# A change to a kernel

A Trainium2 kernel in raw Bass. Each change is traced through the code before it is run; then its result is given, and at the end why.

## The inputs

From the reference program:

~~~python
D_MODEL = 1024
BATCH = 1
SEQ = 1024
DEPTH = 1
CHUNK = 64
NORM_EPS = 1e-6
HG_HEADS = 4
HG_DK = 128
HG_DV = 128
HG_KEY = HG_HEADS * HG_DK
HG_VAL = HG_HEADS * HG_DV
GLA_HEADS = 4
GLA_DK = 64
GLA_DV = 128
GLA_KEY = GLA_HEADS * GLA_DK
GLA_VAL = GLA_HEADS * GLA_DV
GLA_RANK = 16
GLA_TAU = 16.0
ML_HEADS = 4
ML_DK = 64
ML_DV = 128
ML_KEY = ML_HEADS * ML_DK
ML_VAL = ML_HEADS * ML_DV
CONV_K = 4
D_MIX = HG_VAL + GLA_VAL + ML_VAL
SEGMENTS = (
    ("hg_q", HG_KEY), ("hg_f", HG_KEY), ("hg_i", HG_VAL), ("hg_z", HG_VAL),
    ("gla_q", GLA_KEY), ("gla_k", GLA_KEY), ("gla_v", GLA_VAL), ("gla_a", GLA_RANK), ("gla_z", GLA_VAL),
    ("ml_q", ML_KEY), ("ml_k", ML_KEY), ("ml_v", ML_VAL), ("ml_i", ML_HEADS), ("ml_f", ML_HEADS),
    ("ml_o", ML_VAL), ("ml_z", ML_VAL),
)
N_IN = (3 * HG_KEY + HG_VAL) - HG_KEY + HG_VAL + (2 * GLA_KEY + 2 * GLA_VAL + GLA_RANK) + (2 * ML_KEY + 3 * ML_VAL + 2 * ML_HEADS)
_first_inputs = first_inputs
RET_HEADS = 4
def setup_inputs(seed=0):
    out = dict(first_inputs(seed))
    for name, value in second_inputs(seed + 1).items():
        if name != "x":
            out[name + "_2"] = value
    for name, value in third_inputs(seed + 2).items():
        if name != "x":
            out[name + "_3"] = value
    return out
def setup_inputs(seed=0):
    import zlib
    import numpy as np
    out = dict(_drawn_inputs(seed))
    spreads = {}
    factors = {}
    for name, (base, spread) in spreads.items():
        noise = np.random.default_rng([zlib.crc32(name.encode()), seed]).standard_normal(out[name].shape)
        drawn = base * np.exp(spread * noise) if base else spread * noise
        out[name] = jnp.asarray(drawn.astype(out[name].dtype))
    for name, factor in factors.items():
        out[name] = (out[name] * factor).astype(out[name].dtype)
    return out
~~~

## The kernel

This version passes the check below. Parts that the changes do not touch are left out, as marked.

~~~python
from contextlib import ExitStack
import numpy as np
import concourse.bass as bass
from concourse import mybir
from concourse.alu_op_type import AluOpType as ALU
ACT = mybir.ActivationFunctionType
F32 = mybir.dt.float32
F32R = mybir.dt.float32r
U32 = mybir.dt.uint32
P = 128
T = 1024
D = 1024
KD = D // P
C = 128
NCH = T // C
# ... lines 16 to 74 left out
class TokenScales:
    def __init__(self, core, st, g1, g2, x, parked, park):
        self.core, self.g1, self.g2, self.x, self.parked, self.park = core, g1, g2, x, parked, park
        self.acc, self.sq = st.sb("acc", [P, 2, T]), st.sb("sq", [P, 2, T])
# ... lines 79 to 81 left out
        self.gains_step, self.squared, self.summed, self.totalled, self.var_step, self.var_ready, self.rooted = (
            st.sem(n) for n in ("gains_step", "squared", "summed", "totalled", "var_step", "var_ready", "rooted"))
# ... lines 84 to 87 left out
        core = self.core
# ... lines 89 to 94 left out
    def square(self, act, e, added):
# ... lines 96 to 99 left out
        act.activation(dst, self.x[:, e, :], ACT.Square).then_inc(self.squared, 1)
    def sum(self, dve, e):
        g, sq, acc = self.core.gains[:, 0, e:e + 1], self.sq[:, e % 2, :], self.acc
        dve.wait_ge(self.squared, e + 1)
# ... lines 104 to 106 left out
        else:
            dve.wait_ge(self.summed, e)
            dve.tensor_tensor(acc[:, 0, :], acc[:, 0, :], sq, ALU.add)
            dve.scalar_tensor_tensor(acc[:, 1, :], sq, g, acc[:, 1, :], ALU.mult, ALU.add).then_inc(self.summed, 1)
    def add_up(self, pe):
# ... lines 112 to 117 left out
        pe.wait_ge(self.squared, KD)
# ... lines 119 to 135 left out
def norm_and_first_tile(core, name, x, halves, stream, out, parked, loads=()):
    ring = 4
    with Stage(core.nc, name) as st:
# ... lines 139 to 142 left out
        cut = (even_cut, odd_cut)
        def cut_h(eng, k):
            eng.wait_ge(rounded, k + 1)
            eng.tensor_tensor(halves[1][:, k, :], h[:, k % ring, :], halves[0][:, k, :], ALU.subtract).then_inc(cut[k % 2], 1)
# ... lines 147 to 175 left out
        def _(dve):
            spread_tokens(dve, diag[:, :, :], core.ident[:, :], core.scales[:, 1, :]).then_inc(spread_ready, 1)
            dve.wait_ge(spread_done, 1)
            for k in range(KD):
                if k >= ring:
                    dve.wait_ge(cut[k % 2], (k - ring) // 2 + 1)
# ... lines 182 to 187 left out
        self.core, self.x, self.gain, self.diag, self.scale = core, x, gain, st.sb("diag", [P, NCH, C]), pair(core, 2)
# ... lines 189 to 193 left out
        for half in range(2):
# ... lines 195 to 235 left out
def rms_norm(core, name, src, gain, dst, eps=NORM_EPS, park=None, halves=None, stream=None, loads=()):
    with Stage(core.nc, name) as st:
        sq, acc = st.sb("sq", [P, 2, T]), st.sb("acc", [P, T])
        std, diag = st.sb("std", [P, NCH]), st.sb("diag", [P, NCH, C])
        (squared, added, summed, rooted, inverted, spread_ready, spread_done, normed, parked, rounded, cut, side_loaded) = (
            st.sem(n) for n in ("squared", "added", "summed", "rooted", "inverted", "spread_ready",
# ... lines 242 to 245 left out
        def _(sp):
# ... lines 247 to 251 left out
            if park is not None:
                for k in range(KD):
                    sp.dma_start(park[k * P:(k + 1) * P, :], src[:, k, :]).then_inc(parked, 16)
# ... lines 255 to 262 left out
        def _(act):
            act.activation(acc[:, :], src[:, 0, :], ACT.Square).then_inc(squared, 1)
            for k in range(1, KD):
                if k >= 3:
                    act.wait_ge(added, k - 2)
                act.activation(sq[:, k % 2, :], src[:, k, :], ACT.Square).then_inc(squared, 1)
            act.wait_ge(summed, 1)
            act.activation(std[:, :], total, ACT.Sqrt, bias=core.const(eps)).then_inc(rooted, 1)
            if halves:
                for k in range(KD):
                    act.wait_ge(normed, k + 1)
                    act.activation(halves[0][:, k, :], sq[:, k % 2, :], ACT.Copy).then_inc(rounded, 1)
# ... lines 275 to 286 left out
        def _(dve):
            for k in range(1, KD):
                dve.wait_ge(squared, k + 1)
                if k >= 2:
                    dve.wait_ge(added, k - 1)
                dve.tensor_tensor(acc[:, :], acc[:, :], sq[:, k % 2, :], ALU.add).then_inc(added, 1)
# ... lines 293 to 297 left out
            for k in range(KD + 1):
                if k < KD:
                    if halves and k >= 2:
                        dve.wait_ge(cut, k - 1)
                    dve.scalar_tensor_tensor(sq[:, k % 2, :] if halves else dst[:, k, :], src[:, k, :], core.col(gain, k),
                                             rstd, ALU.mult, ALU.mult).then_inc(normed, 1)
                if halves and k:
                    dve.wait_ge(rounded, k)
                    dve.tensor_tensor(halves[1][:, k - 1, :], sq[:, (k - 1) % 2, :], halves[0][:, k - 1, :],
                                      ALU.subtract).then_inc(cut, 1)
class Stream:
    RING = 2
    def __init__(self, st, wt, y_hi, y_lo):
# ... lines 311 to 314 left out
        self.rounded, self.cut, self.done, self.passed = (st.sem(n) for n in ("w_rounded", "w_cut", "w_done", "w_passed"))
    def load(self, sp, k, u=0, per=0):
        fixed = isinstance(u, int)
        if not fixed or k >= self.RING:
            sp.wait_ge(self.cut, u * per + (k + 1 - self.RING))
        at = (u * per + k) * P if fixed else sp.snap(u * (per * P) + k * P)
        src = self.wt[at:at + P, :] if fixed else self.wt[bass.ds(at, P), :]
        sp.dma_start(self.w[:, k % self.RING, :], src).then_inc(self.loaded[k % self.RING], 16)
    def cut_tile(self, pool, k, u=0, per=0):
        s = k % self.RING
        w, hi, lo = self.w[:, s, :], self.w_hi[:, s, :], self.w_lo[:, s, :]
        if not isinstance(u, int) or k >= self.RING:
            pool.wait_ge(self.done, u * (4 * per) + 4 * (k + 1 - self.RING))
# ... lines 328 to 330 left out
        pool.tensor_tensor(lo, w, hi, ALU.subtract).then_inc(self.cut, 1)
# ... lines 332 to 341 left out
        for half in range(2):
# ... lines 343 to 349 left out
    def multiply_part(self, pe, out, k, part, halves, y_cut=None):
        nk = KD // 2
        for n, (half, ky, t, w, y, start, stop) in enumerate(self.passes(k % self.RING, halves, nk, part)):
            if n == 0:
                pe.wait_ge(self.cut, k + 1)
# ... lines 355 to 357 left out
        ins.then_inc(self.done, 2)
    def multiply_two(self, pe, out, k, u, per, begin, end, halves, kept):
        todo = [(part, p) for part in range(2) for p in self.passes(k % self.RING, halves, KD // 2, part)]
        for n, (part, (half, _, t, w, y, start, stop)) in enumerate(todo):
            if not begin <= n < end:
                continue
            if n == 0:
                pe.wait_ge(self.cut, u * per + (k + 1))
# ... lines 366 to 368 left out
            if stop:
                ins.then_inc(self.done, 1)
    def multiply(self, pe, out, k, u=0, per=0, begin=0, end=48, free=None, y_cut=None, halves=None):
        for n, (half, ky, t, w, y, start, stop) in enumerate(self.passes(k % self.RING, halves or (self.y_hi, self.y_lo))):
            if not begin <= n < end:
                continue
            if n == 0:
                pe.wait_ge(self.cut, u * per + (k + 1))
# ... lines 377 to 384 left out
            if stop:
                ins.then_inc(self.done, 2)
        return ins
class Fill:
    def __init__(self, core, st, stream, pair_n, base, before, kinds, places, ring=2):
        self.core, self.stream, self.out, self.slots = core, stream, pair(core, pair_n), 2 * ring
# ... lines 391 to 401 left out
    def begin(self, act):
        for s in self.stored:
            act.sem_inc(s, 16)
    def keep(self, act, u, n):
        i, half, s = n // 2, n % 2, n % self.slots
# ... lines 407 to 409 left out
        wait_alone(act, self.stream.done, u * (4 * self.per) + (4 * (self.first + i) + 2 * half + 2), self.passed)
# ... lines 411 to 418 left out
    def end(self, act, units):
        for s in range(self.slots):
            act.wait_ge(self.stored[s], units * (32 * self.n // self.slots) + 16)
def joined_projection(core, name, stream, base, halves, gates, first, others, dst, back, gain):
    with Stage(core.nc, name) as st:
# ... lines 424 to 460 left out
        def _(dve):
            residual.spread(dve)
            for e in range(KD):
# ... lines 464 to 467 left out
                dve.wait_ge(stream.done, 4 * (base + e + 1))
# ... lines 469 to 510 left out
class LowerBound:
# ... lines 512 to 516 left out
    def begin(self, dve):
        dve.tensor_tensor(self.e[:, :], self.logits, self.logits, ALU.subtract).then_inc(self.shifted, 1)
# ... lines 519 to 528 left out
class Gates:
    H = 4
    def __init__(self, core, st, stream, w_a2, gl, rows_dram, room, scratch):
        self.core, self.stream, self.w_a2, self.gl, self.rows_dram = core, stream, w_a2, gl, rows_dram
# ... lines 533 to 555 left out
    def activate(self, act):
        core, step = self.core, Chain(act, self.act_step)
        act.wait_ge(self.stream.done, 4)
# ... lines 559 to 576 left out
    def combine(self, dve, freed):
        core, gl, H = self.core, self.gl, self.H
        step = Chain(dve, self.dve_step)
        dve.wait_ge(self.stream.done, 4)
# ... lines 581 to 607 left out
        for n in range(2):
            dve.wait_ge(self.gsoftened, n + 1)
            step(dve.tensor_tensor(gl[:, n, :], gl[:, n, :], self.gmag[:, n, :], ALU.subtract))
            step(dve.tensor_scalar(gl[:, n, :], gl[:, n, :], 1.0 / 16.0, None, ALU.mult))
def hg_branch(core, stream, d, gl, level_mask, fill_kinds, fill_places, parts, y, room):
# ... lines 613 to 618 left out
    with Stage(core.nc, "hg") as st:
# ... lines 620 to 625 left out
        ktok, sq, vT = qs[:, 0, :], qs[:, 1, :], att
        S = {n: st.sem(n) for n in (
            "mask_loaded", "evacuated", "unit_free", "qk_ready", "gate_ready", "log_ready", "expo_ready", "expd",
            "factors", "level_done", "att_kept", "v_turned", "v_kept", "keys_turned", "keys_kept", "update_done",
            "state_ready", "out_done", "squared", "mean_done", "rooted", "dve_step", "passed")}
        A, B = [pair(core, 0), pair(core, 1)], pair(core, 2)
# ... lines 632 to 635 left out
        def done(u, t):
# ... lines 637 to 648 left out
        def _(pe):
            gates.multiply(pe)
            with pe.Fori(0, units) as u:
# ... lines 652 to 658 left out
                pe.wait_ge(S["unit_free"], u + 1)
# ... lines 660 to 698 left out
                pe.wait_ge(S["squared"], u + 1)
                for half in range(2):
                    t = slice(half * 512, half * 512 + 512)
                    ins = pe.matmul(B[:, t], core.mean_p[:, :], sq[:, t], start=True, stop=True)
                ins.then_inc(S["mean_done"], 1)
                fill.advance(pe, u, *span["mean"])
        @block.scalar
        def _(act):
            fill.begin(act)
# ... lines 708 to 710 left out
            with act.Fori(0, units) as u:
                act.wait_ge(stream.done, done(u, 0))
                act.activation(b[:, :], A[1], ACT.Sigmoid, bias=core.col_at("hg_f", u)).then_inc(S["evacuated"], 1)
                act.wait_ge(stream.done, done(u, 1))
# ... lines 715 to 717 left out
                for e in range(LEVELS):
                    act.wait_ge(S["expo_ready"], u * NE + (e + 1))
                    act.activation(ex[:, e % 2, :], ex[:, e % 2, :], ACT.Exp).then_inc(S["expd"], 1)
                    if e == 0:
                        act.wait_ge(stream.done, done(u, 2))
                        act.activation(vT[:, :], A[1], ACT.Identity, bias=core.col_at("hg_i", u)) \
                            .then_inc(S["evacuated"], 1)
                        act.wait_ge(stream.done, done(u, 3))
# ... lines 726 to 740 left out
                act.activation(sq, A[0], ACT.Square).then_inc(S["squared"], 1)
                fill.keep_parts(act, u, *span["out"])
                act.wait_ge(S["mean_done"], u + 1)
# ... lines 744 to 746 left out
            fill.end(act, units)
        @block.vector
        def _(dve):
            steps = 2 + (NCH - 3) + 1 + 2
            bound.begin(dve)
            bound.finish(dve)
            gates.combine(dve, ((S["unit_free"], 1), (fill.kept, 2)))
# ... lines 754 to 756 left out
            def exponents(l):
# ... lines 758 to 760 left out
                ref = be[:, :, m - 1:m].to_broadcast([P, T // (2 * m), m])
                dve.tensor_tensor(ee, ref, be, ALU.subtract)
                dve.tensor_tensor(eo, bo, ref, ALU.subtract).then_inc(S["expo_ready"], 1)
            def keep(n, u):
                wait_alone(dve, S["level_done"], u * (LEVELS + 1) + (n + 1), S["passed"])
                src, dst = chunks(A[n % 2]), chunks(att[:, :])
                if n == 0:
                    ins = dve.tensor_tensor(dst, src, per_chunk(core.ident[:, :]), ALU.mult)
                else:
                    ins = dve.copy_predicated(dst, bits(level_mask[:, n - 1, :]), src)
                ins.then_inc(S["att_kept"], 1)
                dve.wait_ge(S["att_kept"], u * (LEVELS + 1) + (n + 1))
            with dve.Fori(0, units) as u:
# ... lines 774 to 796 left out
                last = chunks(b[:, :])[:, :, C - 1:C].to_broadcast([P, NCH, C])
                dve.tensor_tensor(chunks(ex[:, 0, :]), last, chunks(b[:, :]), ALU.subtract).then_inc(S["expo_ready"], 1)
# ... lines 799 to 814 left out
                dve.tensor_tensor(yo, yo, ks[:, 0, :], ALU.mult).then_inc(S["unit_free"], 1)
                step.ends(steps)
def gla_branch(core, stream, base, source, gl, level_mask, fill_kinds, fill_places, parts, y):
# ... lines 818 to 821 left out
    with Stage(core.nc, "gla") as st:
# ... lines 823 to 829 left out
        ktok, sq, vT = qs[:, 0, :], qs[:, 1, :], att
        S = {n: st.sem(n) for n in (
            "unit_free", "qk_ready", "expo_ready", "expd", "factors", "level_done", "att_kept", "v_turned", "v_kept",
            "keys_turned", "keys_kept", "update_done", "state_ready", "out_done", "squared", "mean_done", "rooted",
            "dve_step", "passed")}
        A, B = [pair(core, 0), pair(core, 1)], pair(core, 2)
# ... lines 836 to 839 left out
        def _(sp):
# ... lines 841 to 851 left out
            sp.wait_ge(S["unit_free"], 2)
# ... lines 853 to 859 left out
        def _(pe):
            with pe.Fori(0, units) as u:
                begin, end = span["start"]
                fill.advance(pe, u, begin, end // 2)
                pe.wait_ge(S["unit_free"], u + 1)
# ... lines 865 to 869 left out
                fill.advance(pe, u, end // 2, end)
# ... lines 871 to 907 left out
                for sub in range(nsub):
                    pe.wait_ge(S["squared"], u * nsub + (sub + 1))
                    if sub:
                        pe.wait_ge(S["rooted"], u * nsub + sub)
                    for half in range(2):
                        t = slice(half * 512, half * 512 + 512)
                        ins = pe.matmul(B[:, t], core.mean_p[:, :], sq[:, t], start=True, stop=True)
                    ins.then_inc(S["mean_done"], 1)
                    fill.advance(pe, u, *span[f"mean{sub}"])
        @block.scalar
        def _(act):
            fill.begin(act)
            act.sem_inc(fill.kept, 2)
            with act.Fori(0, units) as u:
# ... lines 922 to 937 left out
                for sub in range(nsub):
                    act.wait_ge(S["out_done"], u * nsub + (sub + 1))
                    if sub:
                        act.wait_ge(S["mean_done"], u * nsub + sub)
                    act.activation(sq, A[sub], ACT.Square).then_inc(S["squared"], 1)
# ... lines 943 to 947 left out
                act.wait_ge(S["mean_done"], u * nsub + nsub)
                act.activation(ks[:, nsub - 1, :], B, ACT.Sqrt, bias=core.const(NORM_EPS)).then_inc(S["rooted"], 1)
                fill.keep_parts(act, u, *span["mean1"])
            fill.end(act, units)
        @block.vector
        def _(dve):
            steps = 1 + (NCH - 3) + 1 + 3 * nsub - 1
            dve.memset(qs[:, :, :], 0.0)
            dve.memset(ks[:, :, :], 0.0).then_inc(S["unit_free"], 1)
            def exponents(l):
# ... lines 958 to 960 left out
                ref = be[:, :, m - 1:m].to_broadcast([P, T // (2 * m), m])
                dve.tensor_tensor(ee, ref, be, ALU.subtract)
                dve.tensor_tensor(eo, bo, ref, ALU.subtract).then_inc(S["expo_ready"], 1)
            def keep(n, u):
                wait_alone(dve, S["level_done"], u * (LEVELS + 1) + (n + 1), S["passed"])
                for sub in range(nsub):
                    src, dst = chunks(A[sub]), chunks(att[:, sub, :])
                    if n == 0:
                        ins = dve.tensor_tensor(dst, src, per_chunk(core.ident[:, :]), ALU.mult)
                    else:
                        ins = dve.copy_predicated(dst, bits(level_mask[:, n - 1, :]), src)
                ins.then_inc(S["att_kept"], 1)
                dve.wait_ge(S["att_kept"], u * (LEVELS + 1) + (n + 1))
            with dve.Fori(0, units) as u:
# ... lines 975 to 995 left out
                last = chunks(b[:, :])[:, :, C - 1:C].to_broadcast([P, NCH, C])
                dve.tensor_tensor(chunks(ex[:, 0, :]), last, chunks(b[:, :]), ALU.subtract).then_inc(S["expo_ready"], 1)
# ... lines 998 to 1019 left out
                ins.then_inc(S["unit_free"], 1)
                step.ends(steps)
def stream_projection(core, name, stream, base, y, back, dst, halves=None, border=None):
    with Stage(core.nc, name) as st:
# ... lines 1024 to 1029 left out
        def _(sp):
            for k in range(KD if back is not None else 0):
# ... lines 1032 to 1058 left out
        def _(dve):
            for k in range(KD):
                dve.wait_ge(y_rounded, k + 1)
                dve.tensor_tensor(halves[1][:, k, :], y[:, k, :], halves[0][:, k, :], ALU.subtract).then_inc(y_cut, 1)
            if back is not None:
# ... lines 1064 to 1066 left out
            for e in range(KD):
                if border and e:
                    scales.sum(dve, e - 1)
                dve.wait_ge(stream.done, 4 * (base + e + 1))
# ... lines 1071 to 1073 left out
def mlstm_branch(core, stream, base, source, rows_dram, x_park, y, x, y_ml):
# ... lines 1075 to 1079 left out
    with Stage(core.nc, "ml") as st:
# ... lines 1081 to 1091 left out
        sq, vT, ktok = brep, att, flat(state[:, :, :])
        S = {n: st.sem(n) for n in (
            "y_rounded", "y_cut", "unit_free", "columns_turned", "columns_kept", "conv_done", "silu_done", "qk_ready", "v_turned",
            "v_kept", "expo_ready", "expd", "prod_done", "att_ready", "keys_turned", "keys_kept", "update_done", "state_ready",
            "out_done", "gated", "den_read", "squared", "mean_done", "powered", "rooted", "diag_ready", "spread_done", "added", "dve_step")}
        A, B, F = [pair(core, 0), pair(core, 1)], pair(core, 2), pair(core, 3)
# ... lines 1098 to 1102 left out
        def _(sp):
            def tile(n):
                return source[n * P:(n + 1) * P, :]
            def inputs(u):
# ... lines 1107 to 1114 left out
                for sub in range(nsub):
                    h = u * nsub + sub
                    sp.dma_start(brep[:, sub, :], rows_dram[h:h + 1, :].to_broadcast([P, T])).then_inc(rows_loaded[u], 16)
                    sp.dma_start(qdec[rows(sub), :], rows_dram[4 * H + h:4 * H + h + 1, :].to_broadcast([64, T])) \
                        .then_inc(rows_loaded[u], 16)
                if u:
                    sp.wait_ge(S["unit_free"], u + 1)
# ... lines 1122 to 1136 left out
        def _(pool):
            for k in range(KD):
                pool.wait_ge(S["y_rounded"], k + 1)
                pool.tensor_tensor(stream.y_lo[:, k, :], y[:, k, :], stream.y_hi[:, k, :], ALU.subtract).then_inc(S["y_cut"], 1)
# ... lines 1141 to 1143 left out
        def _(pe):
            def fill(u, part):
                for n in range(ends[part], ends[part + 1]):
                    i = u * tiles + n // 16
                    stream.multiply(pe, F, base + i, begin=n % 16 * 3, end=n % 16 * 3 + 3, free=(S["added"], 2 * i + 1),
# ... lines 1149 to 1154 left out
            for u in range(units):
                fill(u, 0)
                pe.wait_ge(S["unit_free"], u + 1)
# ... lines 1158 to 1198 left out
                for sub in range(nsub):
                    pe.wait_ge(S["squared"], u * nsub + (sub + 1))
                    for c in range(NCH):
                        n = M0 + sub * NCH + c
                        ins = pe.matmul(B[:, n:n + 1], sq[:, sub, c * C:c * C + C], core.mean_p[:, 0:1], start=True, stop=True)
                ins.then_inc(S["mean_done"], 1)
# ... lines 1205 to 1213 left out
        def _(act):
            for e in range(KD):
                act.activation(stream.y_hi[:, e, :], y[:, e, :], ACT.Copy).then_inc(S["y_rounded"], 1)
            for u in range(units):
# ... lines 1218 to 1226 left out
                for sub in range(nsub):
                    act.wait_ge(S["gated"], u * nsub + (sub + 1))
                    act.activation(sq[:, sub, :], og[:, sub, :], ACT.Square).then_inc(S["squared"], 1)
# ... lines 1230 to 1232 left out
        def _(dve):
            steps = 2 * 3 + nsub + nsub + 1 + (NCH - 2) + 4 + nsub
            dve.memset(pre[:, :, 0:3], 0.0).then_inc(S["unit_free"], 1)
            dve.sem_inc(S["added"], 2)
            dve.wait_ge(S["unit_free"], 1)
            def add(u, n):
# ... lines 1239 to 1242 left out
                dve.wait_ge(stream.done, 4 * (base + i) + 2 * (half + 1))
                dve.tensor_tensor(x[:, i, t], F[:, t], x[:, i, t], ALU.add).then_inc(S["added"], 1)
            for u in range(units):
                step = Chain(dve, S["dve_step"], u * steps)
                def column(n, sub, width):
                    h = u * nsub + sub
                    return colv[:, n, :, h:h + 1].to_broadcast([P, NCH, width])
# ... lines 1250 to 1264 left out
                for sub in range(nsub):
                    a = chunks(att[:, sub, :])
                    step(dve.tensor_tensor(a, chunks(brep[:, sub, :]), column(0, sub, C), ALU.subtract))
# ... lines 1268 to 1313 left out
                dve.wait_ge(S["mean_done"], u + 1)
# ... lines 1315 to 1330 left out
                ins.then_inc(S["unit_free"], 1)
                add(u, 7)
                step.ends(steps)
def narrow_projection(core, name, stream, base, y, dst, border):
    nk = KD // 2
    with Stage(core.nc, name) as st:
# ... lines 1337 to 1366 left out
        def _(dve):
            for k in range(nk):
                dve.wait_ge(y_rounded, k + 1)
                dve.tensor_tensor(halves[1][:, k, :], y[:, k, :], halves[0][:, k, :], ALU.subtract).then_inc(y_cut, 1)
            scales.gains(dve)
            for e in range(KD):
                if e:
                    scales.sum(dve, e - 1)
                dve.wait_ge(stream.done, 4 * base + 2 * (e + 1))
# ... lines 1376 to 1398 left out
RH, RDK, RDV = 4, 256, 512
# ... lines 1400 to 1442 left out
def retention_branch(core, stream, d):
    order = ["q0", "q1", "k0", "k1", "v0", "v1", "v2", "v3", "g0", "g1", "g2", "g3"]
    nt, units, NV = len(order), RH, RDV // P
    with Stage(core.nc, "ret") as st:
# ... lines 1447 to 1449 left out
        v = core.xT[:, 4:8, :].rearrange("p a t -> p (a t)").rearrange("p (c n d) -> p c n d", c=NCH, n=NV)
        g, o = st.sb("g", [P, NV, T]), st.sb("o", [P, NV, T])
        att = st.sb("att", [P, T])
        ktok = st.sb("ktok", [P, NCH, RDK])
        R = st.sb("R", [P, 2, 2 * RDV])
        vT = R
        turn = ktok[:, :, :].rearrange("p c d -> p (c d)").rearrange("p (a t) -> p a t", a=2)
        sq = v[:, :, :, :].rearrange("p c n d -> p (c n d)").rearrange("p (n t) -> p n t", n=NV)
        S = {n: st.sem(n) for n in (
            "tables", "evacuated", "v_turned", "v_kept", "unit_free", "roped", "prod_done", "att_ready", "q_decayed",
            "keys_turned", "keys_kept", "update_done", "r_ready", "out_done", "o_kept", "mean_done", "centred",
            "squared", "var_done", "rooted", "o_ready", "stored", "dve_step", "passed")}
        A, B = pair(core, 0), [pair(core, 2), pair(core, 3)]
        fill = Fill(core, st, stream, 1, 0, nt, [(ACT.Sigmoid, None)] * (2 * KD // units),
                    places(d["gate_park"], 2 * KD // units))
        tiles = nt + fill.n
        cut = [8, 24]
        per_chunk_parts = (cut[1] - cut[0]) // NCH
        block = st.block()
        @block.sync
        def _(sp):
            sp.dma_start(rope[:, :, :].rearrange("p a t -> p (a t)"), d["c_rope"]).then_inc(S["tables"], 16)
            sp.dma_start(tab[:, :, :, :].rearrange("p a h t -> p (a h t)"), d["c_ret"]).then_inc(S["tables"], 16)
            stream.load_units(sp, 0, tiles, units)
        @block.gpsimd
        def _(pool):
            stream.cut_units(pool, 0, tiles, units)
# ... lines 1477 to 1483 stand in the diff
                    if t:
                        stream.multiply(pe, B[t % 2], t, u, tiles)
                    if t and order[t - 1][0] == "v":
                        n = int(order[t - 1][1])
                        pe.wait_ge(S["evacuated"], u * nt + t)
                        if n:
                            pe.wait_ge(S["v_kept"], u * NV + n)
                        for c in range(NCH):
                            ins = pe.transpose(A[:, c * C:c * C + C], vT[:, n % 2, c * C:c * C + C], core.ident[:, :])
                        ins.then_inc(S["v_turned"], 1)
                pe.wait_ge(S["v_kept"], u * NV + NV)
                pe.wait_ge(S["roped"], u * 2 + 2)
# ... lines 1496 to 1506 left out
                fill.advance(pe, u, 0, cut[0])
# ... lines 1508 to 1510 left out
                for c in range(NCH):
# ... lines 1512 to 1518 left out
                        ins.then_inc(S["update_done"], 1)
                    fill.advance(pe, u, cut[0] + c * per_chunk_parts, cut[0] + (c + 1) * per_chunk_parts)
                    if c >= 2:
                        pe.wait_ge(S["o_kept"], u * NCH + (c - 1))
                    if c >= 1:
                        pe.wait_ge(S["r_ready"], u * (NCH - 1) + c)
                    for j in range(NV):
                        dst = A[:, (c % 2) * 512 + j * P:(c % 2) * 512 + (j + 1) * P]
                        ins = pe.matmul(dst, v[:, c, j, :], att[:, cs], start=True, stop=(c == 0))
                        if c >= 1:
                            for i in range(2):
# ... lines 1530 to 1540 stand in the diff
                    ins.then_inc(S[done], 1)
                    fill.advance(pe, u, begin, end)
                stream.multiply(pe, B[0], tiles, u, tiles)
        @block.scalar
        def _(act):
            fill.begin(act)
            act.sem_inc(fill.kept, 2)
            with act.Fori(0, units) as u:
                for t, what in enumerate(order):
                    act.wait_ge(stream.done, u * (4 * tiles) + (4 * t + 4))
                    src, n = B[t % 2], int(what[1])
                    if what[0] == "v":
                        ins = act.activation(vT[:, n % 2, :], src, ACT.Copy)
                    elif what[0] == "g":
                        ins = act.activation(g[:, n, :], src, ACT.Silu)
                    else:
                        ins = act.activation((q if what[0] == "q" else k)[:, n, :], src, ACT.Copy)
                    ins.then_inc(S["evacuated"], 1)
                    if order[t - 1][0] == "v":
                        n = int(order[t - 1][1])
                        act.wait_ge(S["v_turned"], u * NV + (n + 1))
                        act.activation(v[:, :, n, :], chunks(A), ACT.Copy).then_inc(S["v_kept"], 1)
                for i in range(2):
                    wait_alone(act, S["keys_turned"], u * 2 + (i + 1), S["passed"])
                    act.activation(ktok[:, :, i * P:(i + 1) * P], chunks(B[i]), ACT.Copy,
                                   scale=core.col_at("zeta", u)).then_inc(S["keys_kept"], 1)
                fill.keep_parts(act, u, 0, cut[0])
                for c in range(NCH):
                    if c == (16 - cut[0]) // per_chunk_parts - 1:
                        fill.keep(act, u, 1)
                    act.wait_ge(S["out_done"], u * NCH + (c + 1))
# ... lines 1572 to 1579 stand in the diff
                at = [act.snap(u * (NV * P) + j * P) for j in range(NV)]
                act.wait_ge(S["o_ready"], u + 1)
                for j in range(NV):
                    act.dma_start(d["o_park"][bass.ds(at[j], P), :], o[:, j, :]).then_inc(S["stored"], 16)
                act.wait_ge(S["stored"], u * (16 * NV) + 16 * NV)
            fill.end(act, units)
        @block.vector
        def _(dve):
            per = 2 * 2 + 2
            dve.sem_inc(S["unit_free"], 1)
            dve.wait_ge(S["tables"], 32)
            with dve.Fori(0, units) as u:
                step = Chain(dve, S["dve_step"], u * per)
                for n, x in enumerate((q, k)):
# ... lines 1594 to 1598 left out
                    dve.tensor_tensor(x[:, 0, :], x[:, 0, :], turn[:, 0, :], ALU.subtract)
# ... lines 1600 to 1602 left out
                dve.tensor_tensor(chunks(att[:, :]), chunks(A),
                                  tab[:, 0, bass.ds(u, 1), :].to_broadcast([P, NCH, C]), ALU.mult) \
                    .then_inc(S["att_ready"], 1)
                qc = q[:, :, :].rearrange("p a (c t) -> p (a c) t", t=C)
                dve.tensor_tensor(qc, qc, tab[:, 1, bass.ds(u, 1), :].to_broadcast([P, 2 * NCH, C]), ALU.mult) \
                    .then_inc(S["q_decayed"], 1)
                for c in range(NCH - 1):
                    dve.wait_ge(S["update_done"], u * (NCH - 1) + (c + 1))
                    if c == 0:
                        ins = dve.tensor_copy(R[:, 1, :], B[0])
                    else:
                        dve.wait_ge(S["out_done"], u * NCH + c)
                        ins = dve.scalar_tensor_tensor(R[:, (c + 1) % 2, :], R[:, c % 2, :],
                                                       core.col_at("gamma_chunk", u), B[c % 2], ALU.mult, ALU.add)
# ... lines 1617 to 1624 stand in the diff
                    ins = dve.scalar_tensor_tensor(o[:, j, :], o[:, j, :], core.col_at("ret_gn", u * NV + j),
                                                   att[:, :], ALU.mult, ALU.mult)
                step(ins)
                dve.tensor_tensor(o[:, :, :], o[:, :, :], g[:, :, :], ALU.mult).then_inc(S["o_ready"], 1)
                dve.wait_ge(S["o_ready"], u + 1)
                dve.sem_inc(S["unit_free"], 1)
                step.ends(per)
def gated_products(core, stream, base, sg, g_loaded, gates, first):
    def load(sp, e, added):
        if e >= 2:
            sp.wait_ge(added, e - 1)
        sp.dma_start(sg[:, e % 2, :], gates[(first + e) * P:(first + e + 1) * P, :]).then_inc(g_loaded[e % 2], 16)
    def add(dve, e, out, dst, accumulate, gated, added):
        s = e % 2
        dve.wait_ge(g_loaded[s], 16 * (e // 2) + 16)
        dve.wait_ge(stream.done, 4 * (base + e + 1))
# ... lines 1641 to 1647 left out
def gated_projection(core, name, stream, base, y, gates, first, dst, back, gain):
    with Stage(core.nc, name) as st:
# ... lines 1650 to 1686 left out
        def _(dve):
            for k in range(KD):
                dve.wait_ge(y_rounded, k + 1)
                dve.tensor_tensor(stream.y_lo[:, k, :], y[:, k, :], stream.y_hi[:, k, :], ALU.subtract).then_inc(y_cut, 1)
# ... lines 1691 to 1697 left out
def convolve(core, dve, pad, acc, u, taken, base, begin=0, end=CW):
    for j in range(begin, end):
# ... lines 1700 to 1708 left out
    if end == CW:
# ... lines 1710 to 1712 left out
def conv_and_projection(core, stream, first_tile, base, uT, conv_park, o_dram, gates, mixed):
    nt, ring = 3, 4
    with Stage(core.nc, "conv") as st:
# ... lines 1716 to 1741 left out
        def _(pool):
# ... lines 1743 to 1750 left out
            for k in range(KD):
# ... lines 1752 to 1754 left out
                pool.tensor_tensor(stream.y_lo[:, k, :], mixed[:, k, :], stream.y_hi[:, k, :], ALU.subtract).then_inc(y_cut, 1)
# ... lines 1756 to 1770 left out
        def _(act):
            for u in range(KD):
                for t, (dst, fn) in enumerate(((sig, ACT.Sigmoid), (val, ACT.Copy), (gate, ACT.Silu))):
                    n = nt * u + t
                    act.wait_ge(stream.done, 4 * (first_tile + n + 1))
# ... lines 1776 to 1787 left out
        def _(dve):
            per = CW + 1
            def conv(u, begin, end):
                acc = uT[:, u, :], odd[:, :]
                convolve(core, dve, pads[:, u % ring, :], acc, u, taken, u * per, begin, end)
                if end == CW:
# ... lines 1794 to 1809 left out
def conv_norm_and_projection(core, stream, base, uT, conv_park, o_dram, gates, mixed):
    with Stage(core.nc, "cnorm") as st:
# ... lines 1812 to 1814 left out
        (mean_done, centred, squared, summed, rooted, scaled, activated, inverted, y_rounded, y_cut, gated, added,
         gate_loaded) = (st.sem(n) for n in (
             "mean_done", "centred", "squared", "summed", "rooted", "scaled", "activated", "inverted", "y_rounded",
             "y_cut", "gated", "added", "gate_loaded"))
        mean, power = pair(core, 2), pair(core, 3)
        rstd, sq = mean, stage
# ... lines 1821 to 1844 left out
        def _(pe):
# ... lines 1846 to 1849 left out
            ins.then_inc(mean_done, 1)
            for e in range(2):
                stream.multiply(pe, pair(core, e), base + e, y_cut=y_cut if e == 0 else None)
            for k in range(KD):
                pe.wait_ge(squared, k + 1)
                for half in range(2):
                    t = slice(half * 512, half * 512 + 512)
                    ins = pe.matmul(power[:, t], core.mean_d[:, :], sq[:, k % 2, t], start=(k == 0), stop=(k == KD - 1))
# ... lines 1858 to 1862 left out
        def _(act):
# ... lines 1864 to 1867 left out
            for k in range(KD):
                act.wait_ge(centred, k + 1)
                if k >= 2:
                    act.wait_ge(summed, k - 1)
                act.activation(sq[:, k % 2, :], uT[:, k, :], ACT.Square).then_inc(squared, 1)
# ... lines 1873 to 1878 left out
        def _(dve):
            for k in range(KD):
                dve.wait_ge(y_rounded, k + 1)
                dve.tensor_tensor(stream.y_lo[:, k, :], stage[:, k % 2, :], stream.y_hi[:, k, :], ALU.subtract).then_inc(y_cut, 1)
            dve.wait_ge(mean_done, 1)
            for k in range(KD):
                dve.tensor_tensor(uT[:, k, :], uT[:, k, :], mean, ALU.subtract).then_inc(centred, 1)
# ... lines 1886 to 1958 left out
def stick_breaking_branch(core, stream, base, y, sb_park, xz_park, gate_park, y_park):
# ... lines 1960 to 1962 left out
    with Stage(core.nc, "sb") as st:
# ... lines 1964 to 1970 left out
        S = {n: st.sem(n) for n in (
            "unit_free", "v_turned", "v_kept", "q_scaled", "z_done", "mag_ready", "softened", "keep_ready",
# ... lines 1973 to 1982 left out
        def _(sp):
            def load(dst, sem, at):
                src = sb_park[at:at + P, :] if isinstance(at, int) else sb_park[bass.ds(at, P), :]
                sp.dma_start(dst, src).then_inc(sem, 16)
# ... lines 1987 to 1992 left out
            with sp.Fori(1, units) as u:
# ... lines 1994 to 2000 left out
                sp.wait_ge(S["unit_free"], u + 1)
# ... lines 2002 to 2004 left out
            sp.wait_ge(S["unit_free"], units + 1)
# ... lines 2006 to 2011 left out
        def _(pe):
            with pe.Fori(0, units) as u:
                pe.wait_ge(S["unit_free"], u + 1)
# ... lines 2015 to 2056 left out
        def _(act):
            act.preload_act_table_set("natural_log_exp_and_others")
            fill.begin(act)
# ... lines 2060 to 2081 left out
            fill.end(act, units)
        @block.vector
        def _(dve):
            dve.memset(zeros[:, :], 0.0)
            dve.memset(diag[:, :, :], 0.0).then_inc(S["unit_free"], 1)
            per = 2 * NS
            with dve.Fori(0, units) as u:
# ... lines 2089 to 2091 left out
                for n in range(NS + 1):
                    if n < NS:
# ... lines 2094 to 2100 left out
                        step(dve.scalar_tensor_tensor(keep[:, sub, lo:T], neg[:, sub, lo:T], 0.0, soft[:, sub, lo:T],
                                                      ALU.min, ALU.subtract))
# ... lines 2103 to 2119 left out
                dve.tensor_tensor(yo, yo, O, ALU.mult).then_inc(S["unit_free"], 1)
                step.ends(per)
def ssd_gates(core, stream, base, rows_dram, cols, ct, btok, cb):
    H = SSH
    with Stage(core.nc, "ssdgate") as st:
# ... lines 2125 to 2167 left out
        def _(act):
# ... lines 2169 to 2173 left out
            act.wait_ge(stream.done, 4 * (base + 2))
# ... lines 2175 to 2178 left out
            act.wait_ge(stream.done, 4 * (base + 3))
# ... lines 2180 to 2186 left out
        def _(dve):
            step = Chain(dve, dve_step)
            dve.wait_ge(stream.done, 4 * (base + 1))
# ... lines 2190 to 2199 left out
            last = chunks(cs[:, :])[:, :, C - 1:C].to_broadcast([H, NCH, C])
            dve.tensor_tensor(chunks(de[:, :]), last, chunks(cs[:, :]), ALU.subtract).then_inc(cs_ready, 1)
# ... lines 2202 to 2217 left out
def ssd_branch(core, stream, base, xz_park, rows_dram, cols, ct, btok, cb, y, y_park, gate_park, out_park):
    units, H = 8, SSH
    colv = cols[:, :].rearrange("p (n c h) -> p n c h", n=3, c=NCH)
    with Stage(core.nc, "ssd") as st:
# ... lines 2222 to 2239 left out
        A, F, X, U = (pair(core, n) for n in range(4))
# ... lines 2241 to 2246 left out
        def _(sp):
# ... lines 2248 to 2257 left out
            def load_rows(u, n, dst, sem):
                for sub in range(2):
                    r = n * H + u * 2 + sub
                    sp.dma_start(dst[:, sub, :], rows_dram[r:r + 1, :].to_broadcast([P, T])).then_inc(sem, 16)
# ... lines 2262 to 2310 left out
        def _(pool):
            for u in range(units):
                if u % 4 == 0:
                    for k in range(3):
                        pool.wait_ge(y_rounded, u + k + 1)
                        pool.tensor_tensor(y_lo[:, k, :], raw[u // 4][:, k, :], y_hi[:, k, :], ALU.subtract).then_inc(y_cut, 1)
                stream.cut_tile(pool, base + stream.RING - 1 + u)
        @block.tensor
        def _(pe):
# ... lines 2320 to 2325 left out
            def fill(u, begin, end):
                if u % 4 == 0 and begin == 0 and end:
                    pe.wait_ge(y_cut, u + 4)
                stream.multiply_two(pe, F, base + u, 0, 0, begin, end, (y_hi, y_lo), (kept, 4 * u + 1))
# ... lines 2330 to 2358 left out
        def _(act):
# ... lines 2360 to 2381 left out
            def keep(u, n):
                half = n % 2
                act.wait_ge(gated, 4 * u + n + 1)
                act.wait_ge(stream.done, 4 * (base + u) + n + 1)
# ... lines 2386 to 2410 left out
        def _(dve):
# ... lines 2412 to 2428 left out
            def spread(u, n, sub, width):
                return colv[:, n, :, u * 2 + sub:u * 2 + sub + 1].to_broadcast([P, NCH, width])
# ... lines 2431 to 2466 left out
            def cut_last(b):
                dve.wait_ge(y_rounded, 4 * b + 4)
                dve.tensor_tensor(y_lo[:, 3, :], raw[b][:, 3, :], y_hi[:, 3, :], ALU.subtract).then_inc(y_cut, 1)
# ... lines 2470 to 2498 left out
def rwkv_branch(core, stream, w_up, lo, F, y_park, gate_park, sb_park):
# ... lines 2500 to 2503 left out
    with Stage(core.nc, "rw") as st:
# ... lines 2505 to 2515 left out
        S = {n: st.sem(n) for n in (
            "up_loaded", "y_stored", "evacuated", "unit_free", "raw_free", "mixed", "silu_done", "low_done", "low_kept",
            "kk_raw", "squared", "normed", "rooted", "bonus_in", "bonus_done", "cum_ready", "expd", "factors", "turned", "tok_ready",
            "prods", "prods2", "kept", "level_a", "y_done", "y_kept", "xyx", "x_ready", "w_done", "w_kept",
            "u_done", "u_kept", "sa_done", "sa_ready", "m_done", "m_ready", "out_done", "out_kept",
            "mean_done", "centred", "sq2", "var_done", "rooted2", "dve_step", "passed",
# ... lines 2522 to 2539 left out
        def _(sp):
# ... lines 2541 to 2546 left out
            with sp.Fori(1, units) as u:
# ... lines 2548 to 2550 left out
                sp.wait_ge(S["unit_free"], u + 1)
# ... lines 2552 to 2554 left out
            sp.wait_ge(S["unit_free"], units + 1)
# ... lines 2556 to 2558 left out
        def _(pe):
# ... lines 2560 to 2572 left out
            with pe.Fori(0, units) as u:
# ... lines 2574 to 2587 left out
                pe.wait_ge(S["squared"], u + 1)
# ... lines 2589 to 2685 left out
                block_sum(core.mean_head[:, :], lw, PB).then_inc(S["mean_done"], 1)
                fill.advance(pe, u, TAIL, TAIL + 8)
                pe.wait_ge(S["sq2"], u + 1)
                block_sum(core.mean_head[:, :], cum, PC).then_inc(S["var_done"], 1)
                fill.advance(pe, u, TAIL + 8, 16 * fill.n)
        @block.scalar
        def _(act):
            fill.begin(act)
            act.sem_inc(fill.kept, 2)
            act.wait_ge(stream.done, 4)
# ... lines 2696 to 2698 left out
            with act.Fori(0, units) as u:
                for t in range(nt):
                    act.wait_ge(stream.done, u * (4 * per_unit) + 4 * (RW_UNIT + t + 1))
# ... lines 2702 to 2709 left out
                act.activation(tmp[:, :], kk, ACT.Square).then_inc(S["squared"], 1)
# ... lines 2711 to 2745 left out
                act.wait_ge(S["centred"], u + 1)
                act.activation(cum, lw, ACT.Square).then_inc(S["sq2"], 1)
                act.wait_ge(S["var_done"], u + 1)
# ... lines 2749 to 2769 left out
        def _(dve):
            for a in (at[:, :], ak[:, :], ab[:, :, :], ar[:, :, :]):
                dve.memset(a, 0.0)
            dve.memset(raw[:, 0:1], 0.0).then_inc(S["unit_free"], 1)
            dve.wait_ge(S["unit_free"], 1)
            dve.wait_ge(S["lo_raw"], 1)
            dve.tensor_tensor(bonus, raw[:, 0:T], raw[:, 1:], ALU.subtract).then_inc(S["lo_shifted"], 1)
# ... lines 2777 to 2783 left out
            with dve.Fori(0, units) as u:
# ... lines 2785 to 2861 left out
                dve.wait_ge(S["mean_done"], u + 1)
                dve.tensor_tensor(lw, lw, PB, ALU.subtract).then_inc(S["centred"], 1)
# ... lines 2864 to 2868 left out
                dve.tensor_tensor(yo, yo, lw, ALU.mult).then_inc(S["unit_free"], 1)
# ... lines 2870 to 2987 left out
def build(nc, d, out, index, blocks=(1, 2, 3)):
    core = Core()
    core.nc, core.index = nc, index
    Stage.ended, Stage.cleared = [], []
    with ExitStack() as ctx:
        core.ps = ctx.enter_context(nc.psum_tensor("ps", [P, 8 * 512], F32))
        core.xT = ctx.enter_context(nc.sbuf_tensor("xT", [P, KD, T], F32))
        core.cols = ctx.enter_context(nc.sbuf_tensor("cols_sb", list(d["cols"].shape), F32))
        core.col = lambda name, n: core.cols[:, index[name] + n:index[name] + n + 1]
        core.col_at = lambda name, n: core.cols[:, bass.ds(n + index[name], 1)]
        core.const = lambda v: core.col(v, 0)
        core.scales = ctx.enter_context(nc.sbuf_tensor("token_scales", [P, 2, NCH], F32))
        core.gains = ctx.enter_context(nc.sbuf_tensor("border_gains", [P, 2, KD], F32))
        borders = ctx.enter_context(Stage(nc, "borders"))
        core.x_parked = [borders.sem(f"x{n}_parked") for n in range(2)]
        names = ["ident", "ones", "mean_d", "mean_p", "mean_v", "tri"]
        tiles = {n: ctx.enter_context(nc.sbuf_tensor("c_" + n + "_sb", [P, P], F32)) for n in names}
        core.ident, core.ones, core.mean_d, core.mean_p, core.mean_v, core.tri = (tiles[n] for n in names)
# ... lines 3006 to 3036 left out
~~~

## The check

Each version is built for the chip and then run in the instruction-level simulator with its race detector on. The run must end, and the outputs must be finite and agree with the reference within bounds. A version can fail by a data race, a semaphore race, a deadlock, NaN or inf, wrong values, a read of memory that it has not written, or a refusal by the build. The simulator fills memory that was never written with NaN and refuses most reads of bytes that still belong to an earlier tile.

## Change 1, to the kernel above

~~~diff
--- before.py
+++ after.py
@@ -1477,7 +1477,6 @@
         @block.tensor
         def _(pe):
             with pe.Fori(0, units) as u:
-                pe.wait_ge(S["unit_free"], u + 1)
                 for t, what in enumerate(order):
                     if t >= 2:
                         pe.wait_ge(S["evacuated"], u * nt + (t - 1))
@@ -1530,11 +1529,12 @@
                                 ins = pe.matmul(dst, R[:, c % 2, i * RDV + j * P:i * RDV + (j + 1) * P],
                                                 q[:, i, cs], start=False, stop=(i == 1))
                     ins.then_inc(S["out_done"], 1)
-                for src, ready, n, done, begin, end in ((o, "o_kept", NCH, "mean_done", cut[1], 40),
-                                                    (sq, "squared", 1, "var_done", 40, 4 * 16)):
-                    pe.wait_ge(S[ready], u * n + n)
+                pe.wait_ge(S["o_kept"], u * NCH + NCH)
+                for src, done, begin, end in ((o, "mean_done", cut[1], 40), (sq, "var_done", 40, 4 * 16)):
                     for half in range(2):
                         for j in range(NV):
+                            if src is sq and half == 0:
+                                pe.wait_ge(S["squared"], u * NV + (j + 1))
                             ins = pe.matmul(A[:, half * 512:half * 512 + 512], core.mean_v[:, :],
                                             src[:, j, half * 512:half * 512 + 512],
                                             start=(j == 0), stop=(j == NV - 1))
@@ -1572,8 +1572,9 @@
                     src = A[:, (c % 2) * 512:(c % 2) * 512 + 512].rearrange("p (n t) -> p n t", n=NV)
                     act.activation(o[:, :, c * C:c * C + C], src, ACT.Copy).then_inc(S["o_kept"], 1)
                 fill.keep_parts(act, u, 16, 40)
-                act.wait_ge(S["centred"], u + 1)
-                act.activation(sq, o[:, :, :], ACT.Square).then_inc(S["squared"], 1)
+                for j in range(NV):
+                    act.wait_ge(S["centred"], u * NV + (j + 1))
+                    act.activation(sq[:, j, :], o[:, j, :], ACT.Square).then_inc(S["squared"], 1)
                 act.wait_ge(S["var_done"], u + 1)
                 act.activation(att[:, :], A, ACT.Sqrt, bias=core.const(LN_EPS)).then_inc(S["rooted"], 1)
                 fill.keep_parts(act, u, 40, 4 * 16)
@@ -1617,8 +1618,8 @@
                     ins.then_inc(S["r_ready"], 1)
                     dve.wait_ge(S["r_ready"], u * (NCH - 1) + (c + 1))
                 dve.wait_ge(S["mean_done"], u + 1)
-                dve.tensor_tensor(o[:, :, :], o[:, :, :], A.unsqueeze(1).to_broadcast([P, NV, T]), ALU.subtract) \
-                    .then_inc(S["centred"], 1)
+                for j in range(NV):
+                    dve.tensor_tensor(o[:, j, :], o[:, j, :], A, ALU.subtract).then_inc(S["centred"], 1)
                 dve.wait_ge(S["rooted"], u + 1)
                 step(dve.reciprocal(att[:, :], att[:, :]))
                 for j in range(NV):
~~~

### Trace

1. The hunks in order.
- Hunk 1, PE loop of `retention_branch`: drops `pe.wait_ge(S["unit_free"], u + 1)`.
- Hunk 2, PE tail: one wait `o_kept >= u * NCH + NCH` before a two-pass loop. The `sq` pass now waits `squared >= u * NV + (j + 1)` in half 0 before each j. Touches `A` (pair 0), `o`, `sq`.
- Hunk 3, ACT: the single Square becomes four, each after `centred >= u * NV + (j + 1)`, each incrementing `squared`.
- Hunk 4, DVE: the broadcast subtraction becomes four subtractions `o[:, j, :] - A`, each incrementing `centred`.

2. Hunk 1: does PE now enter unit u+1 too early? The removed wait followed DVE's `dve.sem_inc(S["unit_free"], 1)`, issued after `o_ready`. For t = 0 PE does no work in the loop: tile 0 of the next unit is made by `stream.multiply(pe, B[0], tiles, u, tiles)` at the unit's end, already before that wait. For t = 1 it writes `B[1]`. The printed previous readers of `B[1]` are ACT's evacuations of odd tiles, ACT's `chunks(B[1])` key copy, and DVE's state update at c = 5, the last odd c. PE waited `r_ready >= u * 7 + c` with c = 7, so all seven increments had arrived, and that update is finished. The tail of DVE reads only `A`, `o`, `g` and `att`.

3. For t = 2, PE waits `evacuated >= u * nt + 1`. ACT increments that only after `act.wait_ge(S["o_ready"], u + 1)` of the previous unit, which sits before its DMAs and the end of its loop body. So from t = 2 on, PE is behind DVE's previous unit transitively. Transposes into `A` follow the v tiles' evacuations, thus also ACT's Sqrt of `A` and DVE's `centred`. `q`, `k`, `g`, `vT` and `v` are written by ACT, behind the same `o_ready`. Hunk 1 closes there; `unit_free` is still incremented by DVE only, and its other printed waits belong to other stages.

4. Counts of the new semaphore values, NV = RDV // P = 4.
- Unit 0: DVE raises `centred` to 1, 2, 3, 4; ACT waits 1, 2, 3, 4 and raises `squared` to 1 to 4; PE waits 1 to 4.
- Unit 1: waits 5 to 8 on both. Unit 3, the last (RH = 4 units): waits 13 to 16.
Increments per unit equal the step of the waits. `mean_done` and `var_done` remain one per unit through `ins.then_inc(S[done], 1)`. In half 1 no wait is taken, but half 0 already took `squared >= u * 4 + 4`. `src is sq` compares the same Python object, so the second pass does take the branch. The counts agree.

5. Could the tail deadlock? PE's var pass needs ACT's Square 0, which needs DVE's subtraction 0, which needs `mean_done`, raised by PE before. ACT reaches the Squares after `fill.keep_parts(act, u, 16, 40)`, whose parts 24 to 40 PE issues after the mean matmuls and before the `squared` wait, as before. No cycle appears in the printed lines.

6. Operands. `o[:, j, :]` and `A` are both [P, 1024]; the subtraction has one PSUM input, which the Trainium skill's page "PSUM — Partial Sum Buffer" allows for VectorE. `sq[:, j, :]` is a slice of SBUF that ACT may write. Square j reads `o[:, j, :]` after `centred` j+1, and DVE then writes other slices, so `o` is ordered. `sq` aliases `v`; the last PE read of `v` is in the c = 7 output matmul, before `out_done`, `o_kept`, `mean_done` and `centred`. That alias closes.

7. Question: who still reads `A` when PE starts the variance? The mean lies in `A`, both halves, 1024 fp32 per partition, which is two banks of 2 KiB. All four DVE subtractions read all of `A`. Trip j = 0 of unit 0:
- DVE: `dve.tensor_tensor(o[:, 0, :], o[:, 0, :], A, ALU.subtract)`, `centred` = 1, and DVE goes on with j = 1, reading `A`.
- ACT: the wait for `centred >= 1` passes; Square 0 is written, `squared` = 1.
- PE: `pe.wait_ge(S["squared"], 1)` passes, and it issues `pe.matmul(A[:, 0:512], core.mean_v[:, :], sq[:, 0, 0:512], start=True, ...)`.
That matmul overwrites the mean in the first bank of `A`. DVE's reads for j = 1, 2 and 3 are still to be ordered before it.

8. Does any wait order them? `squared >= 1` carries only `centred >= 1`, which says subtraction 0 has completed. Subtractions 1 to 3 carry `centred` 2 to 4; PE learns of them only through `squared >= 2, 3, 4`, taken before j = 1, 2, 3, after the first write has been issued. In the earlier code the single `centred` came after the whole subtraction and the single `squared` after that, so the first variance matmul was behind every read of the mean. That ordering is exactly what the split removed.

9. Could `fill.advance(pe, u, cut[1], 40)` between the passes provide it? Its body is left out. It issues filler matmuls into pair 1, and the printed printed uses of `fill.kept` belong to ACT. A wait there on ACT's fills concerns parts kept before `centred`, since `fill.keep_parts(act, u, 16, 40)` precedes the `centred` wait in ACT's queue; it cannot carry DVE's later subtractions. The filler does take PE time, so in a given run the subtractions may already be over, with right values. That is timing, and the order remains unestablished.

10. Consequence under the check. The PSUM page states that a TensorE write and a VectorE access to one bank and quadrant at once raise a collision, and that engines have to be kept apart by semaphores per bank and quadrant. Here the write and the reads are of the very same bytes, on all 128 partitions. The check runs with its race detector on, which looks for accesses that nothing orders.

11. Remaining places. For half 1, PE writes `A[:, 512:1024]` only after `squared >= u * 4 + 4`, hence after all four subtractions; that half is clean. ACT's Sqrt follows `var_done`. DVE's reciprocal follows `rooted`, and its in-place products follow its own subtractions with that wait between. `att` was last read by PE in the output matmuls, before `out_done`. Nothing else fails.

12. Weighing. The removed `unit_free` wait is redundant by `r_ready` and `o_ready`; the counts fit; the operands are legal. The fault is the first variance matmul into `A[:, 0:512]` against DVE's later reads of the mean for j = 1 to 3, unordered on every unit. Wrong values would follow only if the timing lets the write land early, while the missing order holds on every schedule. The forecast is a data race on PSUM, met in unit 0.

Verdict before the run: it fails with a data race (chance of passing: 5 in 100).

### Result

The version failed with a data race.

~~~text
PsumBankConflict: PSUM bank conflict (core 0): PE WRITE(ps) and the earlier DVE READ(ps) both use PSUM bank 0, partitions 0-31, and nothing orders them: the earlier instruction is DVE instruction #631 and engine PE is only synchronized with DVE instructions through #628.
Prior Instruction I-6813 : DVE TensorTensor out=[dt.float32@ret_o_set+3072:[[4096, 128], [1, 1024]]] in=[dt.float32@ret_o_set+3072:[[4096, 128], [1, 1024]], dt.float32@ps_set:[[4096, 128], [1, 1024]]] op=AluOpType.subtract  update:S[ret_centred]++1
Current Instruction I-6264 :  PE Matmult wait:S[ret_squared]>=R[PE_tmp_5617] out=[dt.float32@ps_set:[[4096, 128], [1, 512]]] in=[dt.float32@xT_set+4096:[[8192, 128], [1, 512]], dt.float32@c_mean_v_sb_set:[[128, 128], [1, 128]]] start_tensor_calc=True stop_tensor_calc=False tile_size=(128, 128) tile_position=(0, 0) 
~~~

## Trying a fix

Steps 7 and 8 found it. The PE write is the variance matmul into `A[:, 0:512]`, PSUM bank 0. DVE #631, at offset 3072 = 3 * 1024, is subtraction j = 3; #628 is subtraction 0. PE lacks a wait for all `centred` increments before that write.

~~~diff
--- before.py
+++ after.py
@@ -1532,4 +1532,6 @@
                 pe.wait_ge(S["o_kept"], u * NCH + NCH)
                 for src, done, begin, end in ((o, "mean_done", cut[1], 40), (sq, "var_done", 40, 4 * 16)):
+                    if src is sq:
+                        pe.wait_ge(S["centred"], u * NV + NV)
                     for half in range(2):
                         for j in range(NV):
~~~

The wait for `centred >= u * NV + NV` puts every subtraction's read of `A` before the first variance matmul, while squares and subtractions stay split by j. DVE needs only `mean_done` for these four increments, so no cycle arises, and the count matches 4 per unit. The remaining risk lies in unit 1 and later, which the first run did not reach: the dropped `unit_free` wait may meet a left-out line. The printed orders make that unlikely. Chance of passing: 86 in 100.

The patched version passed the check.

The run confirms that the message is gone and that the whole patched version passes, later units included; it was not run on a chip. The patch cures the fault with the least order needed: the four subtractions and four Squares may still overlap, and only the variance matmuls wait for all reads of the mean. No hunk was tested alone. The printed code shows no other place to mend.

## Why change 1 failed

The deciding rule is the bank-conflict check's: a TensorE write and a VectorE read of one bank and quadrant that nothing orders are reported; the Trainium skill's page "PSUM — Partial Sum Buffer" has the harm behind it: the two at once raise an error, and the colliding read mostly returns wrong data. Before the change, one `centred` followed the whole subtraction and one `squared` followed that. A chip run could be harmed whenever the two overlap; this was not run on one.

The trace in hindsight. The forecast of the trace was right. Steps 7 and 8 decided it: `squared >= 1` carries only `centred >= 1`.

Step 2, "The tail of DVE reads only `A`, `o`, `g` and `att`": it also reads `core.col_at("ret_gn", u * NV + j)`. Step 9, the printed uses of `fill.kept` "belong to ACT": `gates.combine(dve, ((S["unit_free"], 1), (fill.kept, 2)))` passes it to DVE, in another stage.

Step 9 rested partly on the left-out body of `fill.advance`; the message settles that it gave no order. Step 11's "Nothing else fails" is too wide: the matmuls at j = 1 and j = 2 also write `A[:, 0:512]`, and `squared` 2 and 3 carry only `centred` 2 and 3, so some later reads are unordered against them too. The patched version's single wait, before the first of them, covers these as well.

Step 12 calls the removed `unit_free` wait redundant, on the ground of steps 2 and 3. The patched version passed without it, which agrees with them, although that hunk was not tested alone.

To carry over. When one operation that reads a shared PSUM tile is split into several, check that each later write to the tile is ordered after every one of them that reads the same bank and quadrant, not only after the one whose result the overwriting matmul consumes.
